# A change to a kernel

A Trainium2 kernel in Tile. Each change is traced through the code before it is run; then its result is given, and at the end why.

## The inputs

From the reference program:

~~~python
D_MODEL = 1024
BATCH = 1
SEQ = 512
DEPTH = 1
CHUNK = 64
GDN_HEADS = 4
GDN_DK = 128
GDN_DV = 128
CONV_W = 4
GLA_HEADS = 4
GLA_DK = 64
GLA_DV = 128
GLA_RANK = 16
GLA_NORMALIZER = 16.0
HGRN_HEADS = 4
HGRN_EXPAND = 128
HGRN_DV = 128
LB_FLOOR = 1e-30
N_EXPERTS = 16
N_GROUPS = 4
EXPERTS_PER_GROUP = N_EXPERTS // N_GROUPS
TOP_K = 2
D_FF = 256
ALPHA = (2.0 * DEPTH) ** 0.25
BETA = (8.0 * DEPTH) ** -0.25
LN_EPS = 1e-5
RMS_EPS = 1e-6
GDN_QK = GDN_HEADS * GDN_DK
GDN_V = GDN_HEADS * GDN_DV
GLA_QK = GLA_HEADS * GLA_DK
GLA_V = GLA_HEADS * GLA_DV
HGRN_QK = HGRN_HEADS * HGRN_EXPAND
HGRN_V = HGRN_HEADS * HGRN_DV
SPLIT_SIZES = (GDN_QK, GDN_QK, GDN_V, GDN_HEADS, GDN_HEADS, GDN_V,
               GLA_QK, GLA_QK, GLA_V, GLA_RANK, GLA_V,
               HGRN_QK, HGRN_QK, HGRN_V, HGRN_V,
               D_MODEL, D_MODEL, D_MODEL)
SPLIT_POINTS = tuple(int(v) for v in np.cumsum(SPLIT_SIZES)[:-1])
IN_WIDTH = int(sum(SPLIT_SIZES))
~~~

The reference program's inputs, by name, type and shape:

~~~text
x: float32 [1, 512, 1024]
ln0_g: float32 [1024]
ln0_b: float32 [1024]
w_in: float32 [1, 1024, 8728]
gdn_conv: float32 [1, 4, 1536]
gdn_a_log: float32 [1, 4]
gdn_dt_bias: float32 [1, 4]
gdn_norm: float32 [1, 128]
gla_w2: float32 [1, 16, 256]
gla_b2: float32 [1, 256]
gla_norm: float32 [1, 128]
hgrn_lb_logits: float32 [1, 512]
hgrn_norm: float32 [1, 128]
w_br_a: float32 [1, 512, 1024]
w_br_b: float32 [1, 512, 1024]
w_br_c: float32 [1, 512, 1024]
w_out: float32 [1, 1024, 1024]
ln1_g: float32 [1, 1024]
ln1_b: float32 [1, 1024]
w_router: float32 [1024, 16]
router_bias: float32 [16]
w_gate: float32 [1, 16, 1024, 256]
w_up: float32 [1, 16, 1024, 256]
w_down: float32 [1, 16, 256, 1024]
ln2_g: float32 [1, 1024]
ln2_b: float32 [1, 1024]
~~~

## The kernel

This version passes the check below. Parts that the changes do not touch are left out, as marked.

~~~python
import math
from collections import deque
from contextlib import ExitStack
import concourse.bass as bass
import concourse.tile as tile
from concourse import mybir
from concourse._compat import with_exitstack
F32 = mybir.dt.float32
F32R = mybir.dt.float32r
BF = mybir.dt.bfloat16
I32 = mybir.dt.int32
U8 = mybir.dt.uint8
AF = mybir.ActivationFunctionType
ALU = mybir.AluOpType
PSUM = bass.MemoryType.PSUM
DRAM = bass.MemoryType.DRAM
P = 128
T = 512
NT = T // P
D = 1024
KD = D // P
H = 4
ALPHA = 2.0 ** 0.25
LN_EPS = 1e-5
RMS_EPS = 1e-6
LB_FLOOR = 1e-30
AQ, AK, AV, ABT, ADT, AG = 0, 512, 1024, 1536, 1540, 1544
BQ, BK, BV, BLR, BG = 2056, 2312, 2568, 3080, 3096
CQ, CF, CI, CG = 3608, 4120, 4632, 5144
MA, MB, MC = 5656, 6680, 7704
INW = 8728
# ... lines 32 to 37 left out
):
    nc = tc.nc
    V, S, G, TE = nc.vector, nc.scalar, nc.gpsimd, nc.tensor
    def dram(a, off, ap):
        return bass.AP(tensor=a.tensor, offset=a.offset + off, ap=ap)
    scrp = ctx.enter_context(tc.tile_pool(name="scrp", bufs=1))
    const = ctx.enter_context(tc.tile_pool(name="const", bufs=1))
    sm = ctx.enter_context(tc.tile_pool(name="sm", bufs=2))
    dr = ctx.enter_context(tc.tile_pool(name="dr", bufs=1, space=DRAM))
    tiles, owner = {}, {}
    freed = {F32: deque(), F32R: deque()}
    class Pages:
        def __init__(self, name, n, dt, side="left"):
            self.ctx, self.dt = ExitStack(), dt
            pool = self.ctx.enter_context(tc.tile_pool(name=name, bufs=1, side=side, reuse_waits="tile"))
# ... lines 53 to 68 left out
    def new(shape, dt=F32, last=False, long=False, at=None):
        f = freed[dt]
        i = f[-1] if last else next(i for i in f if i[0] == (at or i[0]) and not (long and i[0] in ("fy", "fo")))
        f.remove(i)
        a = view(i, shape, dt)
        owner[id(a)] = (i, dt, a)
        return a
    def drop(*aps):
        for a in aps:
            i, dt, _ = owner.pop(id(a))
            freed[dt].append(i)
    class Ring:
        def __init__(self, n, dt=F32, last=False):
            self.pages = [new((P, D), dt, last=last) for _ in range(n)]
# ... lines 83 to 87 left out
        def drop(self):
            drop(*self.pages)
    pp = ctx.enter_context(tc.tile_pool(name="pp", bufs=4, space=PSUM))
    pm = ctx.enter_context(tc.tile_pool(name="pm", bufs=4, space=PSUM))
# ... lines 92 to 95 left out
    def scr():
        return scrp.tile([P, T], F32, name="scr", tag="scr", bufs=4)
# ... lines 98 to 100 left out
    ctx.enter_context(tc.tile_pool(name="pad", bufs=1, side="right")).tile([P, 120], F32, name="pad")
    rh = Pages("rh", 8, F32R, side="right")
    stp = [new((P, 4, 2, P)) for _ in range(2)]
    def flat(a):
        return a.rearrange("p a b -> p (a b)")
    def pin(ins):
        return tc.keep_in_program_order(ins)
    class Pinned:
        def __init__(self, eng):
            self.eng = eng
        def __getattr__(self, name):
            f = getattr(self.eng, name)
            return lambda *a, **k: pin(f(*a, **k))
    def pst(pool, shape=(P, T)):
        return pool.tile(list(shape), F32, name="ps")
    xv = x.rearrange("b (n p) d -> (b n) p d", p=P)
    if True:
        vrow = new((P, P))
        nc.scalar.dma_start(vrow[0:8], dram(ln0_g, 0, [[P, 8], [1, P]]))
        nc.scalar.dma_start(vrow[8:16], dram(ln0_b, 0, [[P, 8], [1, P]]))
        nc.scalar.dma_start(vrow[16:64], dram(gdn_conv, 0, [[P, 48], [1, P]]))
# ... lines 122 to 128 stand in the diff
        G.affine_select(out=ident, in_=ident, pattern=[[-1, P]], compare_op=ALU.not_equal,
                        fill=1.0, base=0, channel_multiplier=1)
        def cols(a, n, name):
            t = const.tile([P, n], F32, name=name)
            with tc.issue_after(started.ins):
                nc.scalar.dma_start(t, dram(a, 0, [[1, P], [P, n]]))
            return t
        def rsqrt(src, n, eps, scale, nm="rs", V=V):
            a = sm.tile([P, 4, n], F32, name=nm, bufs=2)
            r = sm.tile([P, n], F32, name=nm + "o", bufs=3)
            v, y, t = a[:, 0], a[:, 1], a[:, 2]
            V.tensor_scalar(v, src, scale, eps, op0=ALU.mult, op1=ALU.add)
            V.tensor_scalar(y.bitcast(I32), v.bitcast(I32), 1, None, op0=ALU.logical_shift_right)
            V.tensor_scalar(y.bitcast(I32), y.bitcast(I32), -1.0, float(0x5f3759df), op0=ALU.mult, op1=ALU.add)
            V.tensor_scalar(v, v, -0.5, None, op0=ALU.mult)
            for i in range(3):
                o = r if i == 2 else y
                if n == 1:
                    V.tensor_scalar(t, y, y, v, op0=ALU.mult, op1=ALU.mult)
                else:
                    V.tensor_mul(t, y, y)
                    V.tensor_mul(t, t, v)
                V.scalar_tensor_tensor(o, t, 1.5, y, op0=ALU.add, op1=ALU.mult)
# ... lines 152 to 213 stand in the diff
            hk, lk = hT[0][k // 2][:, k % 2], hT[1][k // 2][:, k % 2]
            started = X.activation(hf, pk[k], AF.Identity, bias=b0[:, k:k + 1], scale=g0[:, k:k + 1])
            if k % 3 < 2:
                W.tensor_copy(hk, hf)
# ... lines 218 to 226 stand in the diff
        G.affine_select(out=U, in_=ones, pattern=[[1, P]], compare_op=ALU.is_ge,
                        fill=0.0, base=0, channel_multiplier=-1)
        masks = new((P, 8, P))
        LS = masks[:, 7]
        G.affine_select(out=LS, in_=ones, pattern=[[-1, P]], compare_op=ALU.is_gt,
                        fill=0.0, base=0, channel_multiplier=1)
        lmask, cmask = {}, {}
        behind = G.tensor_copy(nr0[:, NT - 1, 4:5], hT[1][KD // 2 - 1][:, 1, 0:1].bitcast(F32))
        with tc.issue_after(behind.ins):
            for si, s in enumerate((2, 4, 8, 16, 32, 64, 128)):
# ... lines 237 to 240 left out
                G.affine_select(out=v, in_=v, pattern=[[-s, P // s], [0, hf]], compare_op=ALU.is_ge,
                                fill=0.0, base=0, channel_multiplier=1)
                G.affine_select(out=v, in_=v, pattern=[[s, P // s], [0, hf]], compare_op=ALU.is_ge,
                                fill=0.0, base=hf - 1, channel_multiplier=-1)
                lmask[s] = lm
            for s in lmask:
                cm = const.tile([P, 64], U8, name=f"cm{s}")
# ... lines 248 to 251 left out
            for u in range(0, P, 32):
                b = slice(u, u + 32)
                G.tensor_copy(cmk[b, 0], ident[b, b])
                G.tensor_copy(cmk[b, 1:6], masks[b, 0:5, b])
    drop(*xt, vrow)
    def split(src, h=None, l=None, pinned=False, V=V):
        shp = list(src.shape)
        a = whs(shp, F32R) if h is None else h
        b = wls(shp, F32R) if l is None else l
        S.copy(a, src)
        i = V.tensor_sub(b, src, a.bitcast(F32))
        if pinned:
            pin(i)
        return a, b
    def w_half(a, row, col, stride):
        raw = raws((P, 4, 256))
        nc.sync.dma_start(raw, dram(a, row * stride + col, [[stride, P], [stride * P, 4], [1, 256]]))
        with tc.issue_after(started.ins):
            return split(raw)
    def mm3(ps, w, h, k0, k1, start=True, stop=True):
        for k in range(k0, k1):
            TE.matmul(ps, w(0, k), h(0, k), start=start and k == k0, stop=False)
            TE.matmul(ps, w(0, k), h(1, k), start=False, stop=False)
            last = TE.matmul(ps, w(1, k), h(0, k), start=False, stop=stop and k == k1 - 1)
        return last
    def pairs(t, sl=slice(0, T)):
# ... lines 278 to 289 stand in the diff
                yield
    def tm_steps(col, consume):
        ps = [pst(pp), pst(pp)]
        for u in range(2):
            w = w_half(w_in, 512 * u, col, INW)
            for n in range(NT):
                mm3(ps[n // 2][:, (n % 2) * 256:(n % 2) * 256 + 256], pairs(hT, slice(n * P, (n + 1) * P)),
                    seg(w, slice(0, 256)), 4 * u, 4 * u + 4, u == 0 and n % 2 == 0, u == 1 and n % 2 == 1)
                if u and n % 2:
                    for i in (n - 1, n):
                        consume(i, ps[i // 2][:, (i % 2) * 256:(i % 2) * 256 + 256])
                yield
    def proj_cm(col, consume):
        for _ in cm_steps(col, consume):
            pass
    class Filler:
        def __init__(self):
            self.q, self.begun = deque(), None
        def add(self, steps):
            self.q.append(steps)
            return steps
        def __call__(self, n, spare=0):
            while n and self.q:
                if self.q[0] is not self.begun and len(freed[F32]) < spare:
                    return
                self.begun = self.q[0]
                try:
                    next(self.q[0])
                    n -= 1
                except StopIteration:
                    self.q.popleft()
        def until(self, steps):
            while steps in self.q:
                self(1)
    fill = Filler()
# ... lines 325 to 331 stand in the diff
        else:
            with tc.issue_after(act[0].ins):
                i = f()
        act[0] = i
        return i
    def exp_ln():
        after(lambda: S.preload_act_table_set("natural_log_exp_and_others"))
    def sigm(dst, src):
        V.tensor_scalar(dst, src, -1.0, 88.0, op0=ALU.mult, op1=ALU.min)
        S.activation(dst, dst, AF.Exp)
        S.activation(dst, dst, AF.Ln, bias=1.0)
        S.activation(dst, dst, AF.Exp, scale=-1.0)
    def conv_to(dst, base, table):
        def f(c, ps):
            y = scr()
            j0 = base + c
            S.activation(y, ps, AF.Copy, scale=convw[:, 3, j0:j0 + 1])
            for j in (2, 1, 0):
                sh = 3 - j
                V.scalar_tensor_tensor(y[:, sh:], ps[:, :T - sh], convw[:, j, j0:j0 + 1],
                                       y[:, sh:], op0=ALU.mult, op1=ALU.add)
            if table:
                after(lambda: S.activation(dst[:, c], y, AF.Silu))
            else:
                sigm(dst[:, c], y)
                V.tensor_mul(dst[:, c], dst[:, c], y)
        return f
# ... lines 359 to 436 stand in the diff
            return sm.tile([P, n], F32, name="sa" + nm)
        def four(f):
            for q in range(NL // 4):
                f(slice(4 * q, 4 * q + 4), [(c, 4 * q + c, slice(c * P, (c + 1) * P)) for c in range(4)])
        gsel = new((P, NL, P))
        gated = G.tensor_mul(gsel, bcol(gd, NL), brow(LS, NL))
        dec = new((P, NL, P))
        def f(qs, cs):
            ps = pst(pm)
            for c, i, sl in cs:
                TE.matmul(ps[:, sl], gsel[:, i], U, start=True, stop=True)
            after(lambda: S.activation(flat(dec[:, qs]), ps, AF.Exp))
            G.tensor_mul(dec[:, qs], dec[:, qs], brow(U, 4))
# ... lines 450 to 457 stand in the diff
                ps = pst(pm)
                for c, i, sl in cs:
                    TE.transpose(ps[:, sl], src[:, i], ident)
                if ss is not None:
                    for c, i, sl in cs:
                        sq = sm.tile([P, P], F32, name="sq", tag="sq", bufs=2)
                        S.activation(sq, ps[:, sl], AF.Square, accum_out=ss[:, i:i + 1])
                if dst is not None:
# ... lines 466 to 487 stand in the diff
                    TE.matmul(ps[:, sl], kb[:, i], rhs[:, i], start=True, stop=True)
                for c, i, sl in cs:
# ... lines 490 to 499 stand in the diff
        Mc, Ec, Dc, Gc = (cp[:, j] for j in range(4))
        mc = new((P, 4, NL, 32))
        for u in B32:
            EN.tensor_copy(Mc[u], Mt[u, :, u])
        mk = lambda j: cmk[:, j][:, None, :].to_broadcast([P, NL, 32])
        with tc.issue_after(gated.ins):
            G.memset(Gc, 0.0)
        V.tensor_mul(Ec, Mc, mk(1))
# ... lines 508 to 511 left out
        for li, s in enumerate((4, 8, 16, 32)):
# ... lines 513 to 518 left out
            ps = pst(pm, (P, NL, 16))
            tiny(ps, mc[:, li], hv(Dc)[:, :, :, 0])
            S.copy(hv(Gc)[:, :, :, 0], half(ps))
            fill(3, 8)
            ps = pst(pm, (P, NL, 16))
# ... lines 524 to 527 left out
            fill(3, 8)
            yield
        E, Gl, Dm = (new((P, NL, P)) for _ in range(3))
        with tc.issue_after(gated.ins):
# ... lines 532 to 534 left out
        for s in (64, 128):
            def blocks(qs, cs):
                hf = s // 2
                bl = [(slice(u, u + hf), slice(u + hf, u + s)) for u in range(0, P, s)]
                ps = pst(pm, (P, 4, hf))
                for c, i, sl in cs:
                    for u, v in bl:
                        TE.matmul(ps[v, c], Mt[u, i, v], Dc[u, i] if s == 64 else Dm[u, i, u], start=True, stop=True)
                for u, v in bl:
                    S.copy(Gl[v, qs, u], ps[v])
                fill(3, 8)
                ps = pst(pm, (P, 4, hf))
                for c, i, sl in cs:
                    for u, v in bl:
                        TE.matmul(ps[u, c], Gl[v, i, u], E[v, i, v], start=True, stop=True)
                for u, v in bl:
                    V.tensor_scalar(E[u, qs, v], ps[u], -1.0, None, op0=ALU.mult)
                if s < P:
                    ps = pst(pm, (P, 4, s))
                    for c, i, sl in cs:
                        TE.transpose(ps[:s, c], E[:s, i, :s], ident[:s, :s])
                    S.copy(Dm[:s, qs, :s], ps[:s])
# ... lines 557 to 562 stand in the diff
            V.tensor_mul(Es[:, qs], E[:, qs], bcol(ne[:, qs], 4))
            ps = pst(pm)
            for c, i, sl in cs:
                TE.matmul(ps[:, sl], ktok[:, i], Es[:, i], start=True, stop=True)
            S.copy(flat(WT[:, qs]), ps)
        four(f)
        drop(Es)
        G.tensor_mul(ktok, ktok, bcol(ksc, NL))
        yield
        oA = new((P, NL, P), long=True)
        St = None
        W2 = 2 * P
        hs = [(h, slice(h * P, (h + 1) * P)) for h in range(2)]
        for n in range(NT):
            psz = pst(pm)
            for h, sl in hs:
                i = h * NT + n
                TE.matmul(psz[:, sl], E[:, i], vtok[:, i], start=True, stop=n == 0)
# ... lines 581 to 583 left out
            S.copy(flat(z), psz[:, :W2])
            pso = pst(pm)
            if n:
                for h, sl in hs:
                    TE.matmul(pso[:, W2 + h * P:W2 + (h + 1) * P], qb[:, h * NT + n], St[:, h], start=True, stop=True)
            if n < NT - 1:
# ... lines 590 to 597 left out
                else:
                    S.copy(flat(Sn), psz[:, W2:])
            for h, sl in hs:
                TE.matmul(pso[:, sl], at[:, h * NT + n], z[:, h], start=True, stop=True)
            for h, sl in hs:
                i = h * NT + n
                S.activation(oA[:, i], pso[:, sl], AF.Copy, scale=qs0[:, i:i + 1])
                if n:
                    V.scalar_tensor_tensor(oA[:, i], pso[:, W2 + h * P:W2 + (h + 1) * P], qs1[:, i:i + 1],
                                           oA[:, i], op0=ALU.mult, op1=ALU.add)
            if n < NT - 1:
                St = Sn
# ... lines 610 to 629 stand in the diff
        q = new((P, 2, T))
        r.append(q)
        def query(c, ps):
            t = scr()
            sigm(t, ps)
            V.scalar_tensor_tensor(q[:, c], ps, 128.0 ** -0.5, t, op0=ALU.mult, op1=ALU.mult)
        yield from cm_steps(CQ + 256 * g, query)
    def c_forget(g, r):
        k, la = (new((P, 2, T)) for _ in range(2))
        r += [k, la]
        def forget(c, ps):
            t = [scr() for _ in range(2)]
            h = 2 * g + c
            S.activation(t[0], ps, AF.Abs)
            S.activation(t[0], t[0], AF.Exp, scale=-1.0)
            S.activation(t[0], t[0], AF.Ln, bias=1.0)
            V.scalar_tensor_tensor(t[1], ps, 0.0, t[0], op0=ALU.max, op1=ALU.add)
            V.scalar_tensor_tensor(t[0], ps, 0.0, t[0], op0=ALU.min, op1=ALU.subtract)
            S.activation(t[1], t[1], AF.Exp, scale=-1.0)
            V.tensor_scalar(k[:, c], t[1], lbt[:, 3, h:h + 1], None, op0=ALU.mult)
            V.tensor_scalar(t[1], t[0], lbt[:, 4, h:h + 1], lbt[:, 2, h:h + 1], op0=ALU.add, op1=ALU.min)
            V.tensor_scalar(t[0], t[0], lbt[:, 4, h:h + 1], lbt[:, 2, h:h + 1], op0=ALU.add, op1=ALU.max)
            V.tensor_sub(t[1], t[1], t[0])
            S.activation(t[1], t[1], AF.Exp)
            S.activation(t[1], t[1], AF.Ln, bias=1.0)
            V.tensor_add(la[:, c], t[0], t[1])
        yield from cm_steps(CF + 256 * g, forget)
    def value(col, r):
        v = new((P, NT, 256))
        r.append(v)
        yield from tm_steps(col, put_tm(v))
    def heads(vs):
        return [v[:, :, i * P:(i + 1) * P] for v in vs for i in range(2)]
    def b_proj(r):
# ... lines 664 to 675 stand in the diff
            S.activation(t[1], t[1], AF.Exp, scale=-1.0)
            S.activation(t[1], t[1], AF.Ln, bias=1.0)
            V.scalar_tensor_tensor(t[0], t[0], 0.0, t[1], op0=ALU.min, op1=ALU.subtract)
            V.tensor_scalar(la[:, g], t[0], 1.0 / 16.0, None, op0=ALU.mult)
        drop(sml)
        yield from cm_steps(BK, lambda c, ps: S.copy(k[:, c], ps))
        yield from cm_steps(BQ, lambda c, ps: S.activation(q[:, c], ps, AF.Copy, scale=64.0 ** -0.5))
    def diag(nm, q, k, la, values, pair):
        NH = 4 if pair else 2
        tl = lambda a: a.rearrange("p a (n t) -> p (a n) t", t=P)
        qb, kb, lb = tl(q), tl(k), tl(la)
        rows = (lambda h: slice(64 * (h % 2), 64 * (h % 2) + 64)) if pair else (lambda h: slice(0, P))
# ... lines 688 to 690 left out
        for a in range(2):
            kq = scr()
            V.tensor_mul(kq, k[:, a], q[:, a])
            for h in (2 * a, 2 * a + 1) if pair else (a,):
                ps = pst(pm)
                TE.matmul(ps, ones[rows(h)], kq[rows(h)], start=True, stop=True)
                V.tensor_mul(atv(h), ps.rearrange("p (a b) -> p a b", b=P), brow(ident, NT))
        R = new((P, NL, P))
# ... lines 699 to 701 left out
        if pair:
            qp = [new((P, NL, 2, 64))]
            qt = qp * 2
            G.memset(qp[0], 0.0)
        else:
            qp = [new((P, 2, NL, 64))]
            qt = [qp[0][:, i] for i in range(2)]
        es = Ring(2)
        yield
        for li, s in enumerate((2, 4, 8, 16, 32, 64, 128)):
# ... lines 712 to 714 left out
            Pv, Rv, qv, kv = sp(lb), sp(R), sp(qb), sp(kb)
            ee = es((P, 2, NL * 64))
            e = ee[:, 0].rearrange("p (b w) -> p b w", w=hf)
            S.activation(e, Pv[:, :, 1], AF.Exp)
            qd = qt[li % 2]
            if pair:
                for u in range(2):
                    r = slice(64 * u, 64 * u + 64)
                    V.tensor_mul(qd[r, :, u].rearrange("p t (b w) -> p t b w", w=hf),
                                 qb[r].rearrange("p t (b two w) -> p t b two w", two=2, w=hf)[:, :, :, 1],
                                 e[r].rearrange("p (t b) w -> p t b w", t=NL))
            else:
                V.tensor_mul(qd.rearrange("p t (b w) -> p (t b) w", w=hf), qv[:, :, 1], e)
# ... lines 728 to 747 left out
            else:
                ps = pst(pm, (P, NL, 64))
                if s > 32:
                    for u in range(0, P, s):
                        js, cs = slice(u, u + hf), slice(u // 2, u // 2 + hf)
# ... lines 753 to 769 left out
        ks = new((P, NL, P))
# ... lines 771 to 775 left out
        for st, _ in values:
            fill.until(st)
        vp = [v for _, r in values for v in r]
# ... lines 779 to 811 left out
    def later(steps, *a):
        r = []
        return fill.add(steps(*a, r)), r
    def weave(a, b=None, lead=0, more=0):
        res, live, i = [None, None], [a, b] if b else [a], 0
# ... lines 817 to 829 left out
    def gate(col, r):
        t = new((P, NT, 256), long=True)
        r.append(t)
        yield from tm_steps(col, put_tm(t))
    def finish(o, gt, ncol):
        ss = sm.tile([P, NL], F32, name="fss")
        for i in range(NL):
            sq = sm.tile([P, P], F32, name="sq", tag="sq", bufs=2)
            S.activation(sq, o[:, i], AF.Square, accum_out=ss[:, i:i + 1])
        r = rsqrt(ss, NL, RMS_EPS, 1.0 / P)
# ... lines 840 to 843 left out
        hi, lo = new((P, 2, T), F32R, at="ro"), new((P, 2, T), F32R, at="ro")
        for h in range(2):
            ps = pst(pm)
            for n in range(NT):
                TE.transpose(ps[:, n * P:(n + 1) * P], o[:, h * NT + n], ident)
            t = scr()
            S.activation(t, ps, AF.Copy, scale=ncol)
            V.tensor_copy(hi[:, h], t)
            V.tensor_sub(lo[:, h], t, hi[:, h].bitcast(F32))
        drop(o, gt)
        return hi, lo
    def branch(bi, o, gt, nrm, mcol, wb):
        ncol = cols(nrm, 1, f"nrm{bi}")
        for t in gt:
            after(lambda: S.activation(flat(t), flat(t), AF.Silu))
        r = [finish(o[g], gt[g], ncol) for g in range(2)]
        oT = ([a for a, _ in r], [b for _, b in r])
        for s in range(4):
            if bi == 0:
                y.append(new((P, 2, T)))
            wb_ = w_half(wb, 0, 256 * s, D)
            def merge(c, ps):
                sg = scr()
                S.activation(sg, ps, AF.Sigmoid)
                ps = pst(pm)
                mm3(ps, seg(wb_, slice(c * P, (c + 1) * P)), pairs(oT), 0, 4)
# ... lines 870 to 874 left out
            proj_cm(mcol + 256 * s, merge)
            if bi == 2:
                h, l = split(y[s], new((P, 2, T), F32R, at="ry"), new((P, 2, T), F32R, at="ry"))
                drop(y[s])
                yT[0].append(h)
                yT[1].append(l)
        drop(*oT[0], *oT[1])
    def ap1():
# ... lines 883 to 891 stand in the diff
    f0 = later(c_forget, 0)
    q0 = later(c_query, 0)
    vC0 = later(value, CI)
# ... lines 895 to 901 stand in the diff
        next(mA)
        fill(2, 8)
    fill.until(q0[0])
    oA1, oC0 = weave(mA, diag("C0", *q0[1], *f0[1], [vC0], False), 0, 4)
    drop(masks)
    oA = [oA0, oA1]
    fill.until(f1[0])
    fB = later(b_proj)
    vB = [later(value, BV + 256 * g) for g in range(2)]
    oC1, _ = weave(diag("C1", *q1[1], *f1[1], [vC1], False), more=4)
    oC = oC0 + oC1
    fill.until(fB[0])
    gC = [later(gate, CG + 256 * g) for g in range(2)]
    gB = [later(gate, BG + 256 * g) for g in range(2)]
    oB, _ = weave(diag("B", *fB[1], vB, True), more=4)
    for st, _ in gC + gB:
        fill.until(st)
    gA, gC, gB = ([t for _, r in g for t in r] for g in (gA, gC, gB))
    drop(*stp)
# ... lines 921 to 924 left out
    branch(0, oA, gA, gdn_norm, MA, w_br_a)
    y2d = dr.tile([2 * T, D], F32, name="y2d")
    zero = new((P, D))
    G.memset(zero, 0.0)
    for n in range(NT):
        nc.scalar.dma_start(y2d[T + n * P:T + (n + 1) * P], zero)
    drop(zero)
    branch(1, oC, gC, hgrn_norm, MC, w_br_c)
    g1, b1 = cols(ln1_g, KD, "g1"), cols(ln1_b, KD, "b1")
# ... lines 934 to 936 left out
    h1d = dr.tile([T, D], F32, name="h1d")
    wr = scr()[:, :KD * E].rearrange("p (k e) -> p k e", e=E)
    nc.scalar.dma_start(wr, dram(w_router, 0, [[E, P], [E * P, KD], [1, E]]))
    gwr = const.tile([P, KD, E], F32, name="gwr")
    V.tensor_mul(gwr, wr, g1[:, :, None].to_broadcast([P, KD, E]))
    V.tensor_mul(wr, wr, b1[:, :, None].to_broadcast([P, KD, E]))
    kw = sm.tile([P, 2, E], F32, name="kw")
    for i, a in enumerate((gwr, wr)):
        V.tensor_reduce(kw[:, i], a.rearrange("p k e -> p e k"), axis=mybir.AxisListType.X, op=ALU.add)
    ps = pst(pm)
    TE.matmul(ps[:, :2 * E], ones, flat(kw), start=True, stop=True)
    gb = const.tile([P, 2, E], F32, name="gb")
    V.tensor_copy(flat(gb), ps[:, :2 * E])
    sgw, bwr = gb[:, 0], gb[:, 1]
    rb = bcast(router_bias, E, "rb")
    SUb = const.tile([P, P], BF, name="SUb")
    pin(V.tensor_sub(SUb, U, ident))
    pj = const.tile([P, 1], I32, name="pj")
    G.iota(pj, pattern=[[0, 1]], base=0, channel_multiplier=1)
    fi = sm.tile([P, P], I32, name="fi", tag="sq", bufs=2)
    G.iota(fi, pattern=[[1, P]], base=0, channel_multiplier=0)
    slot = const.tile([P, P], F32, name="slot")
# ... lines 959 to 983 left out
    def wo_unit(ch, u, *hl):
        raw = raws((P, 2, T))
# ... lines 986 to 988 left out
    G.tensor_scalar(b0r, b0r, ALPHA, None, op0=ALU.mult)
# ... lines 990 to 994 left out
        V.scalar_tensor_tensor(t, t, ALPHA, g0r, op0=ALU.mult, op1=ALU.mult)
# ... lines 996 to 1000 left out
    raws = Ring(4)
    for t in (whs, wls):
        t.i += 1
    def ln1(n):
        t = ah[n]
        st = sm.tile([P, 2, 6], F32, name="bst1", bufs=4)
        mv = sm.tile([P, 4], F32, name="mv1", bufs=4)
        m, nm = mv[:, 0:1], mv[:, 2:3]
        l16 = U[:E] if n % 2 else ga.rearrange("p a h n -> p (a h n)")[:E]
        r = []
        W = Pinned(V) if n == NT - 1 else V
        def half(c, psw):
            cs = slice(c * T, (c + 1) * T)
# ... lines 1014 to 1035 left out
        def scores():
            if n < NT - 1:
                TE.transpose(psl[0][:, n * E:(n + 1) * E], l16, ident[:E, :E])
            W.bn_aggr(mv[:, 0:2], flat(st))
            W.tensor_scalar(nm, m, -1.0, None, op0=ALU.mult)
            if n == NT - 1:
                S.activation(t[:, 256:], t[:, 256:], AF.Identity, bias=nm)
                G.tensor_mul(t[:, 256:], t[:, 256:], g1r[:, 256:])
                W.scalar_tensor_tensor(t[:, :256], t[:, :256], m, g1r[:, :256], op0=ALU.subtract, op1=ALU.mult)
            r.append(rsqrt(mv[:, 1:2], 1, LN_EPS, 1.0, nm="rs1", V=W))
            W.tensor_mul(mv[:, 3:4], nm, r[0])
            lg = sm.tile([P, 3, E], F32, name="lg", tag="lg", bufs=2)
            W.scalar_tensor_tensor(lg[:, 0], sgw, mv[:, 3:4], bwr, op0=ALU.mult, op1=ALU.add)
            nl = 2 if n == NT - 1 else 1
            for c in range(nl):
                W.scalar_tensor_tensor(lg[:, c + 1], psl[c][:, n * E:(n + 1) * E], r[0], lg[:, c], op0=ALU.mult, op1=ALU.add)
            act[0] = S.activation(sco[:, n], lg[:, nl], AF.Sigmoid)
            if n == NT - 1:
                W.scalar_tensor_tensor(t[:, :256], t[:, :256], r[0], b1r[:, :256], op0=ALU.mult, op1=ALU.add)
# ... lines 1055 to 1067 left out
    def choose(n0, n1, V):
# ... lines 1069 to 1102 left out
        later = rc[:, n0:n1, :, 2].rearrange("p m (g e) -> p m g e", e=4)
# ... lines 1104 to 1118 left out
        ps = pst(pm)
# ... lines 1120 to 1129 left out
    psw = [pst(pp) for _ in range(NT)]
# ... lines 1131 to 1139 left out
    TE = Pinned(nc.tensor)
    for n in range(NT):
        ps = pst(pp)
# ... lines 1143 to 1154 left out
    for _ in lns[3][1](1):
        pass
    TE = nc.tensor
    half, logits, scores, rows = lns[3]
# ... lines 1159 to 1168 left out
    xTs, whs, wls = Ring(4, F32R), Ring(3, F32R), Ring(3, F32R)
# ... lines 1170 to 1172 left out
    raws = Ring(len(freed[F32]))
# ... lines 1174 to 1176 left out
    def slots(es, pv, cv, gi, si, wi, mid=None, V=V):
        m = len(es)
        ps, psw = pst(pm), pst(pm)
# ... lines 1180 to 1209 left out
    def weights(e):
        r = []
        for u in range(6):
            raw = raws((P, 2, T))
# ... lines 1214 to 1220 left out
    def ex_in(xg):
        xT = [xTs((P, KD, P), F32R), xTs((P, KD, P), F32R)]
        for q in range(2):
# ... lines 1224 to 1226 left out
            qs = slice(4 * q, 4 * q + 4)
# ... lines 1228 to 1230 left out
    def ex_up(xT, raw, pinned=False, e=0):
        ps = pst(pp)
# ... lines 1233 to 1236 left out
    def ex_down(ps, raw, wcol, sidx_col, m=2 * T, e=0):
# ... lines 1238 to 1240 left out
        ps = pst(pm)
# ... lines 1242 to 1248 left out
        ps = [pst(pp), pst(pp)]
# ... lines 1250 to 1276 left out
    ps = pst(pp)
# ... lines 1278 to 1284 left out
        ps = ex_up(xT, wts, pinned=e == 0, e=e)
# ... lines 1286 to 1336 left out
    W = Pinned(V)
# ... lines 1338 to 1342 left out
        W.scalar_tensor_tensor(t, t, 1.0, y2[n], op0=ALU.mult, op1=ALU.add, accum_out=su[:, 0, n:n + 1])
# ... lines 1344 to 1357 left out
    def store(n, cs=slice(0, D)):
# ... lines 1359 to 1389 left out
def kernel(**inputs):
# ... lines 1391 to 1397 left out
    for name in _INS:
        a = _np.ascontiguousarray(inputs[name])
        arrays[f"in_{name}_dram"] = a
        args.append(nc.dram_tensor(f"in_{name}_dram", a.shape, _mybir.dt.from_np(a.dtype), kind="ExternalInput").ap())
    for i, (shape, dtype) in enumerate(_OUTS):
        dt = _mybir.dt.from_np(_np.dtype(dtype))
        args.append(nc.dram_tensor(f"out_{i}_dram", shape, dt, kind="ExternalOutput").ap())
# ... lines 1405 to 1408 left out
~~~

## The check

Each version is built for the chip and then run in the instruction-level simulator with its race detector on. The run must end, and the outputs must be finite and agree with the reference within bounds. A version can fail by a data race, a semaphore race, a deadlock, NaN or inf, wrong values, a read of memory that it has not written, or a refusal by the build. The simulator fills memory that was never written with NaN and refuses most reads of bytes that still belong to an earlier tile. Tile gives a tile its slot at its first write; tiles of one tag take their slots in the order in which the code first writes them, while other ready work may be reordered; a deadlock over slots is found when the kernel is built.

## Change 1, to the kernel above

~~~diff
--- before.py
+++ after.py
@@ -122,7 +122,7 @@
         xt = []
         for n in range(NT):
             t = new((P, D))
-            nc.sync.dma_start(t, xv[n])
+            pin(nc.sync.dma_start(t, xv[n]))
             xt.append(t)
         ident = const.tile([P, P], F32, name="ident")
         G.memset(ident, 0.0)
@@ -152,62 +152,78 @@
             return r
         raws, whs, wls = Ring(3), Ring(3, F32R), Ring(3, F32R)
         S.preload_act_table_set("natural_log_exp_and_others")
-        W, X, TP = Pinned(V), Pinned(S), Pinned(TE)
+        W, X, TP, GP, Y = (Pinned(e) for e in (V, S, TE, G, nc.sync))
         onb = const.tile([P, P], BF, name="onb")
         W.memset(onb, 1.0)
         eps0 = sm.tile([P, 1], F32, name="eps0", bufs=1)
         W.memset(eps0, LN_EPS)
-        def warm(ps, n):
+        LW = 280
+        k3 = [(j, list(range(3 * j, min(3 * j + 3, KD)))) for j in range(3)]
+        lead = []
+        for j, ks in k3:
+            raw = raws((P, 3, 288))
+            for c, col, w in ((0, BLR, 16), (16, ABT, 264)):
+                Y.dma_start(raw[:, :len(ks), c:c + w],
+                            dram(w_in, 3 * j * P * INW + col, [[INW, P], [INW * P, len(ks)], [1, w]]))
+            lead.append([t[:, :len(ks), :LW] for t in (raw, whs((P, 3, 288), F32R), wls((P, 3, 288), F32R))])
+        alog, dtb = (const.tile([P, H], F32, name=nm) for nm in ("alog", "dtb"))
+        for t, a in ((alog, gdn_a_log), (dtb, gdn_dt_bias)):
+            Y.dma_start(t, dram(a, 0, [[0, P], [1, H]]))
+        lbt = const.tile([P, 6, H], F32, name="lbt")
+        Y.dma_start(lbt[:, 0], dram(hgrn_lb_logits, 0, [[1, P], [P, H]]))
+        def warm(n):
             for _ in range(n):
-                TP.matmul(ps.rearrange("p (a b) -> p a b", b=P), onb, onb[:, None, :].to_broadcast([P, NT, P]),
+                TP.matmul(psw.rearrange("p (a b) -> p a b", b=P), onb, onb[:, None, :].to_broadcast([P, NT, P]),
                           start=True, stop=True)
         psw = pst(pm)
-        warm(psw, 20)
-        ps = pst(pm)
-        TP.transpose(ps[:, :64], vrow[0:64], ident[0:64, 0:64])
+        warm(19)
+        TP.transpose(psw[:, :64], vrow[0:64], ident[0:64, 0:64])
         vcol = const.tile([P, 64], F32, name="vcol")
-        X.copy(vcol, ps[:, :64])
         g0, b0 = vcol[:, 0:8], vcol[:, 8:16]
         convw = vcol[:, 16:64].rearrange("p (t c) -> p t c", c=12)
         mr0 = const.tile([P, NT, 2], F32, name="mr0")
         st0 = sm.tile([P, NT, 2, 6], F32, name="bst0", tag="lg", bufs=2)
-        nr0 = sm.tile([P, NT, 16], F32, name="nr0", bufs=1)
+        nr0 = sm.tile([P, NT, 24], F32, name="nr0", bufs=1)
         pk = [pst(pp) for _ in range(4)] + [pst(pm) for _ in range(4)]
-        SPLIT = 640
+        part = lambda n: (mr0[:, n, 0:1], mr0[:, n, 1:2], *(nr0[:, n, i:i + 1] for i in range(4)))
         def stats0(n):
+            m, v, y, h, t, nr = part(n)
             for i in range(2):
                 W.bn_stats(st0[:, n, i], xt[n][:, i * 512:(i + 1) * 512])
             W.bn_aggr(mr0[:, n], flat(st0[:, n]))
-            m, v, (y, h, nm) = mr0[:, n, 0:1], mr0[:, n, 1:2], (nr0[:, n, i:i + 1] for i in range(3))
+            GP.tensor_scalar(h, v, -0.5, -0.5 * LN_EPS, op0=ALU.mult, op1=ALU.add)
+        def root0(n):
+            m, v, y, h, t, nr = part(n)
             X.activation(y, v, AF.Ln, bias=eps0)
             X.activation(y, y, AF.Exp, scale=-0.5)
-            W.tensor_scalar(h, v, -0.5, -0.5 * LN_EPS, op0=ALU.mult, op1=ALU.add)
-        def norm0(n):
-            m, r, (y, h, nm) = mr0[:, n, 0:1], mr0[:, n, 1:2], (nr0[:, n, i:i + 1] for i in range(3))
-            t, nr = nr0[:, n, 3:4], nr0[:, n, 2:3]
-            W.tensor_scalar(t, y, y, h, op0=ALU.mult, op1=ALU.mult)
-            W.scalar_tensor_tensor(r, t, 1.5, y, op0=ALU.add, op1=ALU.mult)
-            c = SPLIT if n == NT - 1 else 256
-            W.scalar_tensor_tensor(nr, m, -1.0, r, op0=ALU.mult, op1=ALU.mult)
-            W.tensor_scalar(xt[n][:, :c], xt[n][:, :c], m, r, op0=ALU.subtract, op1=ALU.mult)
-            X.activation(xt[n][:, c:], xt[n][:, c:], AF.Identity, bias=nr, scale=r)
-            for k in range(KD):
+            GP.tensor_scalar(t, y, y, h, op0=ALU.mult, op1=ALU.mult)
+            GP.tensor_scalar(v, t, 1.5, y, op0=ALU.add, op1=ALU.mult)
+            if n < 2:
+                GP.tensor_scalar(nr, m, -1.0, v, op0=ALU.mult, op1=ALU.mult)
+        def norm0(n, eng, c0=0, c1=D):
+            m, r, y, h, t, nr = part(n)
+            cs = slice(c0, c1)
+            if eng is X:
+                X.activation(xt[n][:, cs], xt[n][:, cs], AF.Identity, bias=nr, scale=r)
+            else:
+                W.tensor_scalar(xt[n][:, cs], xt[n][:, cs], m, r, op0=ALU.subtract, op1=ALU.mult)
+            for k in range(c0 // P, c1 // P):
                 TP.transpose(pk[k][:, n * P:(n + 1) * P], xt[n][:, k * P:(k + 1) * P], ident)
-        wp = []
-        for u in range(2):
-            raw = raws((P, 4, 256))
-            nc.sync.dma_start(raw, dram(w_in, 512 * u * INW + AK, [[INW, P], [INW * P, 4], [1, 256]]))
-            wp.append((raw, whs((P, 4, 256)), wls((P, 4, 256))))
-        stats0(0)
-        stats0(1)
-        norm0(0)
-        stats0(2)
-        norm0(1)
-        stats0(3)
-        norm0(2)
-        X.copy(wp[0][1], wp[0][0])
-        norm0(3)
-        W.tensor_sub(wp[0][2], wp[0][0], wp[0][1].bitcast(F32))
+        for n in range(NT):
+            stats0(n)
+        root0(0)
+        root0(1)
+        X.copy(vcol, psw[:, :64])
+        norm0(0, X)
+        root0(2)
+        norm0(1, X, 0, T)
+        root0(3)
+        norm0(1, X, T)
+        norm0(2, W)
+        X.copy(lead[0][1], lead[0][0])
+        norm0(3, W, 0, T)
+        norm0(3, W, T)
+        W.tensor_sub(lead[0][2], lead[0][0], lead[0][1].bitcast(F32))
         hT = [[new((P, 2, T), F32R, at="rh") for k in range(KD // 2)] for b in range(2)]
         for k in range(KD):
             hf = scr()
@@ -218,9 +234,10 @@
             else:
                 started = X.activation(hk, pk[k], AF.Identity, bias=b0[:, k:k + 1], scale=g0[:, k:k + 1])
             split0 = W.tensor_sub(lk, hf, hk.bitcast(F32))
-            if k == 2:
-                X.copy(wp[1][1], wp[1][0])
-                W.tensor_sub(wp[1][2], wp[1][0], wp[1][1].bitcast(F32))
+            if k in (1, 4):
+                raw, h, l = lead[1 + k // 4]
+                X.copy(h, raw)
+                W.tensor_sub(l, raw, h.bitcast(F32))
         ones = const.tile([P, P], F32, name="ones")
         G.memset(ones, 1.0)
         U = const.tile([P, P], F32, name="U")
@@ -278,12 +295,12 @@
         return lambda b, k: t[b][k // 2][:, k % 2, sl]
     def seg(w, sl):
         return lambda b, k: w[b][:, k % 4, sl]
-    def cm_steps(col, consume, by_k=False):
+    def cm_steps(col, consume):
         ps = [pst(pp), pst(pp)]
         for u in range(2):
-            w = wp[u][1:] if by_k else w_half(w_in, 512 * u, col, INW)
+            w = w_half(w_in, 512 * u, col, INW)
             ck = [(c, k) for c in range(2) for k in (4 * u, 4 * u + 2)]
-            for c, k in sorted(ck, key=lambda a: a[1]) if by_k else ck:
+            for c, k in ck:
                 mm3(ps[c], seg(w, slice(c * P, (c + 1) * P)), pairs(hT), k, k + 2, k == 0, k == 6)
                 if k == 6:
                     consume(c, ps[c])
@@ -325,7 +342,7 @@
     NL = 2 * NT
     bcol = lambda a, n, m=P: a[:, :, None].to_broadcast([P, n, m])
     brow = lambda a, n: a[:, None, :].to_broadcast([P, n, a.shape[1]])
-    act = [None]
+    act = [started]
     def after(f):
         if act[0] is None:
             i = f()
@@ -359,78 +376,78 @@
     def a_proj(g, col, base, table, r):
         t = new((P, 2, T))
         r.append(t)
-        yield from cm_steps(col + 256 * g, conv_to(t, base + 2 * g, table), g == 0 and col == AK)
+        yield from cm_steps(col + 256 * g, conv_to(t, base + 2 * g, table))
     A_COLS = (AK, 4), (AQ, 0), (AV, 8)
     akqv = [[], []]
-    for cb in A_COLS:
-        for _ in a_proj(0, *cb, True, akqv[0]):
-            pass
-    sw = raws((P, KD, 48))
-    G.memset(sw, 0.0)
-    nc.scalar.dma_start(sw[:, :, 0:8], dram(w_in, ABT, [[INW, P], [INW * P, KD], [1, 8]]))
-    nc.scalar.dma_start(sw[:, :, 32:48], dram(w_in, BLR, [[INW, P], [INW * P, KD], [1, 16]]))
-    swh = whs((P, KD, 48), F32R)
-    swl = wls((P, KD, 48), F32R)
-    V.tensor_copy(swh, sw)
-    V.tensor_sub(swl, sw, swh.bitcast(F32))
-    ps = pst(pp)
-    mm3(ps[:48], lambda b, k: (swh, swl)[b][:, k], pairs(hT), 0, KD)
+    gA0 = new((P, NT, 256), long=True)
     sml = new((P, D))
-    small = sml[0:48, 0:T]
-    V.tensor_copy(small, ps[:48])
-    psb = pst(pm)
+    small = sml[0:16, 0:T]
+    bl = sml[:, 768:768 + NT * 24].rearrange("p (n c) -> p n c", c=24)
+    ps = [pst(pp) for _ in range(NT)]
+    for k in range(KD):
+        for n in range(NT):
+            ns = slice(n * P, (n + 1) * P)
+            mm3(ps[n][:, :LW], pairs(hT, ns), lambda b, k: lead[k // 3][1 + b][:, k % 3], k, k + 1, k == 0, k == KD - 1)
     for n in range(NT):
-        TE.transpose(psb[:, n * 8:(n + 1) * 8], small[0:8, n * P:(n + 1) * P], ident[0:8, 0:8])
-    bd = const.tile([P, NT, 8], F32, name="bd")
-    V.tensor_copy(bd.rearrange("p n c -> p (n c)"), psb[:, :NT * 8])
+        V.tensor_copy(bl[:, n], ps[n][:, 0:24])
+    for n in range(NT):
+        S.copy(gA0[:, n], ps[n][:, 24:LW])
     def bcast(a, n, name):
         t = const.tile([P, n], F32, name=name)
         with tc.issue_after(started.ins):
             nc.scalar.dma_start(t, dram(a, 0, [[0, P], [1, n]]))
         return t
-    alog = bcast(gdn_a_log, H, "alog")
-    dtb = bcast(gdn_dt_bias, H, "dtb")
     ga = const.tile([P, 8, H, NT], F32, name="ga")
     beta = const.tile([P, H * NT], F32, name="beta")
     gdec = const.tile([P, H * NT], F32, name="gdec")
-    xb = bd.rearrange("p n c -> p c n")[:, 0:4]
-    xd = bd.rearrange("p n c -> p c n")[:, 4:8]
+    xb = bl.rearrange("p n c -> p c n")[:, 16:20]
+    xd = bl.rearrange("p n c -> p c n")[:, 20:24]
     hb = lambda a: a[:, :, None].to_broadcast([P, H, NT])
     f2 = lambda a: a.rearrange("p h n -> p (h n)")
-    exp_ln()
     V.tensor_scalar(ga[:, 0], xb, 0.0, None, op0=ALU.min)
-    S.activation(ga[:, 1], xb, AF.Abs)
-    S.activation(ga[:, 1], ga[:, 1], AF.Exp, scale=-1.0)
-    S.activation(ga[:, 0], ga[:, 0], AF.Exp)
+    after(lambda: S.activation(ga[:, 1], xb, AF.Abs))
+    after(lambda: S.activation(ga[:, 1], ga[:, 1], AF.Exp, scale=-1.0))
+    after(lambda: S.activation(ga[:, 0], ga[:, 0], AF.Exp))
     V.tensor_scalar(ga[:, 1], ga[:, 1], 1.0, None, op0=ALU.add)
     V.reciprocal(ga[:, 1], ga[:, 1])
     V.tensor_mul(beta, f2(ga[:, 0]), f2(ga[:, 1]))
-    S.activation(alog, alog, AF.Exp)
+    after(lambda: S.activation(alog, alog, AF.Exp))
     V.tensor_add(ga[:, 2], xd, hb(dtb))
-    S.activation(ga[:, 3], ga[:, 2], AF.Abs)
-    S.activation(ga[:, 3], ga[:, 3], AF.Exp, scale=-1.0)
+    after(lambda: S.activation(ga[:, 3], ga[:, 2], AF.Abs))
+    after(lambda: S.activation(ga[:, 3], ga[:, 3], AF.Exp, scale=-1.0))
     V.tensor_scalar(ga[:, 4], ga[:, 3], 1.0, None, op0=ALU.add)
     V.tensor_scalar(ga[:, 5], ga[:, 4], -1.0, None, op0=ALU.add)
     V.tensor_sub(ga[:, 5], ga[:, 3], ga[:, 5])
     V.reciprocal(ga[:, 6], ga[:, 4])
     V.tensor_mul(ga[:, 5], ga[:, 5], ga[:, 6])
-    S.activation(ga[:, 4], ga[:, 4], AF.Ln)
+    after(lambda: S.activation(ga[:, 4], ga[:, 4], AF.Ln))
     V.tensor_add(ga[:, 5], ga[:, 5], ga[:, 4])
     V.scalar_tensor_tensor(ga[:, 5], ga[:, 2], 0.0, ga[:, 5], op0=ALU.max, op1=ALU.add)
     V.tensor_mul(ga[:, 6], ga[:, 5], hb(alog))
     V.tensor_scalar(gdec, f2(ga[:, 6]), -1.0, None, op0=ALU.mult)
+    with tc.issue_after(split0.ins):
+        V.tensor_sub(lbt[:, 1], lbt[:, 0], lbt[:, 0])
+    after(lambda: S.activation(lbt[:, 1], lbt[:, 1], AF.Exp))
+    V.reciprocal(lbt[:, 2], lbt[:, 1])
+    V.tensor_mul(lbt[:, 1], lbt[:, 1], lbt[:, 2])
+    V.tensor_sub(lbt[:, 1], lbt[:, 1], lbt[:, 1])
+    V.tensor_scalar(lbt[:, 1], lbt[:, 1], 0.0, 1.0, op0=ALU.max, op1=ALU.min)
+    V.tensor_scalar(lbt[:, 2], lbt[:, 1], LB_FLOOR, 2.0 ** 60, op0=ALU.max, op1=ALU.mult)
+    after(lambda: S.activation(lbt[:, 2], lbt[:, 2], AF.Ln))
+    V.tensor_scalar(lbt[:, 2], lbt[:, 2], -60.0 * math.log(2.0), None, op0=ALU.add)
+    V.tensor_scalar(lbt[:, 3], lbt[:, 1], -1.0, 1.0, op0=ALU.mult, op1=ALU.add)
+    after(lambda: S.activation(lbt[:, 4], lbt[:, 3], AF.Ln))
     ecum = const.tile([P, H * NT], F32, name="ecum")
     elast = const.tile([P, H * NT], F32, name="elast")
     nec = const.tile([P, H * NT], F32, name="nec")
     ps = pst(pm)
     TE.matmul(ps[:, 0:16], U, gdec, start=True, stop=True)
     TE.matmul(ps[:, 16:32], ones, gdec, start=True, stop=True)
-    S.activation(ecum, ps[:, 0:16], AF.Exp)
-    S.activation(elast, ps[:, 16:32], AF.Exp)
+    after(lambda: S.activation(ecum, ps[:, 0:16], AF.Exp))
+    after(lambda: S.activation(elast, ps[:, 16:32], AF.Exp))
     V.tensor_scalar(nec, ecum, -1.0, None, op0=ALU.mult)
-    def mixer_a(g):
-        kp, qp, vp = akqv[g]
-        kb, qb, vb = (t.rearrange("p h (n t) -> p (h n) t", t=P) for t in akqv[g])
+    def mixer_a(g, wait=()):
+        by_tile = lambda t: t.rearrange("p h (n t) -> p (h n) t", t=P)
         gs = slice(NL * g, NL * g + NL)
         gd, bt, ec, el, ne = (a[:, gs] for a in (gdec, beta, ecum, elast, nec))
         def st(nm, n=NL):
@@ -450,8 +467,9 @@
         four(f)
         drop(gsel)
         yield
+        kp = akqv[g][0]
+        kb = by_tile(kp)
         ktok = new((P, NL, P))
-        vtok = new((P, NL, P))
         ssk, ssq, bpr, rin, qs0, qs1 = (st(n) for n in ("ssk", "ssq", "bpr", "rin", "qs0", "qs1"))
         def tok(src, ss, dst):
             def f(qs, cs):
@@ -466,22 +484,14 @@
                     dst(qs, ps)
             four(f)
         tok(kb, ssk, lambda qs, ps: S.copy(flat(ktok[:, qs]), ps))
-        tok(qb, ssq, None)
         yield
         rk = rsqrt(ssk, NL, RMS_EPS, 1.0)
-        rq = rsqrt(ssq, NL, RMS_EPS, 1.0)
         V.scalar_tensor_tensor(rin, ssk, RMS_EPS, rk, op0=ALU.add, op1=ALU.mult)
         V.tensor_mul(bpr, rk, rk)
         V.tensor_mul(bpr, bpr, bt)
-        V.tensor_scalar(qs0, rq, 128.0 ** -0.5, None, op0=ALU.mult)
-        V.tensor_mul(qs1, qs0, ec)
-        tok(vb, None, lambda qs, ps: V.tensor_mul(vtok[:, qs], ps.rearrange("p (a b) -> p a b", b=P),
-                                                  bcol(rin[:, qs], 4)))
-        drop(vp)
-        yield
-        Mt = new((P, NL, P))
-        at = new((P, NL, P))
-        for dst, rhs in ((Mt, kb), (at, qb)):
+        ksc = st("ksc")
+        V.tensor_mul(ksc, dec[:, :, P - 1], bpr)
+        def scores(dst, rhs):
             def f(qs, cs):
                 ps = pst(pm)
                 for c, i, sl in cs:
@@ -490,10 +500,32 @@
                     V.scalar_tensor_tensor(dst[:, i], ps[:, sl], bpr[:, i:i + 1], dec[:, i],
                                            op0=ALU.mult, op1=ALU.mult)
             four(f)
+        Mt = new((P, NL, P))
+        scores(Mt, kb)
+        yield
+        qv = []
+        def queries():
+            for j in wait:
+                fill.until(j)
+            qp, vp = akqv[g][1:]
+            qb, vb = by_tile(qp), by_tile(vp)
+            tok(qb, ssq, None)
+            rq = rsqrt(ssq, NL, RMS_EPS, 1.0)
+            V.tensor_scalar(qs0, rq, 128.0 ** -0.5, None, op0=ALU.mult)
+            V.tensor_mul(qs1, qs0, ec)
             yield
-        ksc = st("ksc")
-        V.tensor_mul(ksc, dec[:, :, P - 1], bpr)
-        drop(dec, kp)
+            vtok = new((P, NL, P))
+            tok(vb, None, lambda qs, ps: V.tensor_mul(vtok[:, qs], ps.rearrange("p (a b) -> p a b", b=P),
+                                                      bcol(rin[:, qs], 4)))
+            drop(vp)
+            yield
+            at = new((P, NL, P))
+            scores(at, qb)
+            drop(dec, kp)
+            qv.extend((qp, qb, vtok, at))
+            yield
+        if not wait:
+            yield from queries()
         EN = G if g == 0 else V
         B32 = [slice(32 * u, 32 * u + 32) for u in range(4)]
         cp = new((P, 4, NL, 32))
@@ -557,6 +589,9 @@
             four(blocks)
             yield
         drop(Mt, Dm, Gl, cp, mc)
+        if wait:
+            yield from queries()
+        qp, qb, vtok, at = qv
         WT = new((P, NL, P))
         Es = new((P, NL, P))
         def f(qs, cs):
@@ -610,20 +645,6 @@
             yield
         drop(ktok, vtok, at, E, WT, qp)
         yield oA
-    lbt = const.tile([P, 6, H], F32, name="lbt")
-    with tc.issue_after(started.ins):
-        nc.scalar.dma_start(lbt[:, 0], dram(hgrn_lb_logits, 0, [[1, P], [P, H]]))
-    pin(V.tensor_sub(lbt[:, 1], lbt[:, 0], lbt[:, 0]))
-    S.activation(lbt[:, 1], lbt[:, 1], AF.Exp)
-    V.reciprocal(lbt[:, 2], lbt[:, 1])
-    V.tensor_mul(lbt[:, 1], lbt[:, 1], lbt[:, 2])
-    V.tensor_sub(lbt[:, 1], lbt[:, 1], lbt[:, 1])
-    V.tensor_scalar(lbt[:, 1], lbt[:, 1], 0.0, 1.0, op0=ALU.max, op1=ALU.min)
-    V.tensor_scalar(lbt[:, 2], lbt[:, 1], LB_FLOOR, 2.0 ** 60, op0=ALU.max, op1=ALU.mult)
-    S.activation(lbt[:, 2], lbt[:, 2], AF.Ln)
-    V.tensor_scalar(lbt[:, 2], lbt[:, 2], -60.0 * math.log(2.0), None, op0=ALU.add)
-    V.tensor_scalar(lbt[:, 3], lbt[:, 1], -1.0, 1.0, op0=ALU.mult, op1=ALU.add)
-    S.activation(lbt[:, 4], lbt[:, 3], AF.Ln)
     def put_tm(dst):
         return lambda n, ps: S.copy(dst[:, n], ps)
     def c_query(g, r):
@@ -664,12 +685,16 @@
         q, k, la = (new((P, 2, T)) for _ in range(3))
         r += [q, k, la]
         b2 = cols(gla_b2, 2, "b2")
-        w2 = sml[0:48, T:T + 256]
+        w2 = sml[0:16, T:T + 256]
         with tc.issue_after(started.ins):
-            nc.scalar.dma_start(w2[32:48], dram(gla_w2, 0, [[256, 16], [1, 256]]))
+            nc.scalar.dma_start(w2, dram(gla_w2, 0, [[256, 16], [1, 256]]))
+        ps = pst(pm)
+        for n in range(NT):
+            TE.transpose(ps[0:16, n * P:(n + 1) * P], bl[:, n, 0:16], ident)
+        V.tensor_copy(small, ps[0:16])
         for g in range(2):
             ps = pst(pm)
-            TE.matmul(ps, w2[32:48, g * P:(g + 1) * P], small[32:48], start=True, stop=True)
+            TE.matmul(ps, w2[:, g * P:(g + 1) * P], small, start=True, stop=True)
             t = [scr() for _ in range(2)]
             S.activation(t[0], ps, AF.Identity, bias=b2[:, g:g + 1])
             S.activation(t[1], t[0], AF.Abs)
@@ -883,9 +908,13 @@
         for cb in A_COLS:
             fill.add(a_proj(1, *cb, True, akqv[1]))
         return fill.q[-1]
+    qv = []
+    m0 = mixer_a(0, qv)
+    next(m0)
+    for _ in a_proj(0, *A_COLS[0], True, akqv[0]):
+        pass
+    qv += [fill.add(a_proj(0, *cb, True, akqv[0])) for cb in A_COLS[1:]]
     a1 = ap1()
-    m0 = mixer_a(0)
-    next(m0)
     oA0, _ = weave(m0, more=2)
     fill.until(a1)
     exp_ln()
@@ -895,7 +924,7 @@
     q1 = later(c_query, 1)
     f1 = later(c_forget, 1)
     vC1 = later(value, CI + 256)
-    gA = [later(gate, AG + 256 * g) for g in range(2)]
+    gA = [(None, [gA0]), later(gate, AG + 256)]
     mA = mixer_a(1)
     next(mA)
     for _ in range(8):
~~~

### Trace

**Step 1. The diff, hunk by hunk.**
- x loads: four sync DMAs become pinned.
- Prologue: `wp` goes. `lead` takes all three slots of `raws`, `whs` and `wls` as (P,3,288). `alog`, `dtb` and `lbt` load on sync. `psw` is now the only pm tile before `pk`. `nr0` widens from 16 to 24. Some small layer-norm work moves to GpSimd.
- hT loop: `lead[1]` and `lead[2]` are split at k=1 and k=4.
- `cm_steps` and `a_proj` lose `by_k`; `act` starts at `started`.
- Small projection: `sw`, `psb` and `bd` go. Four pp banks of 280 columns feed `bl` and `gA0`. The `lbt` chain moves up.
- `mixer_a`: `scores` and `queries` are split out, and `queries` is deferred when `wait` is non-empty.
- `b_proj`: transposes `bl` into `small`; `w2` moves to partitions 0–15.
- Driver: q and v of group 0 are queued; `gA[0]` is ready made.

**Step 2. Lead weights.** `k3` gives [0,1,2], [3,4,5], [6,7]. The view holds 3·288 = 864 of 1024 elements. Columns 0:16 come from BLR. Columns 16:280 come from ABT=1536 up to 1800, which is four of AB, four of DT and AG=1544..1799. Row bases are 0, 384 and 768, and the last has two k blocks, ending at row 1023. `[:, :len(ks), :LW]` with LW=280 excludes the unwritten columns 280:288 and the missing third block. All three entries are split: `lead[0]` before the hT loop, `lead[1 + 1//4]` = 1, `lead[1 + 4//4]` = 2. No operand is unwritten.

**Step 3. PSUM in the prologue.** pm has 4 slots, but `psw` plus `pk[4..7]` makes five tiles. Can `pk[7]` wait for ever? Its first write is the transpose k=7 of `norm0(0, X)`, which needs `psw` released, so it needs `X.copy(vcol, psw[:, :64])`. On ScalarE that copy follows `root0(0)` and `root0(1)`, which need bn statistics, and it precedes the activation of `norm0(0)`. On TensorE the `vrow` transpose precedes all `pk` writes. No cycle forms, and `vcol` is read before the bank is reused.

**Step 4. Layer norm scalars.** `part` returns six views: m, v, then `nr0` columns 0..3. `behind` writes column 4, so it is disjoint. GpSimd writes h = -0.5(v+eps), ScalarE writes y, GpSimd writes t = y·y·h and then v = (t+1.5)·y: the old Newton step. v is overwritten after both its readers in program order, and Tile tracks that. `nr` exists for n<2 only. The X branch runs only for n=0 and 1; the W branch uses m and r. Column ranges cover 0:1024 for each n: (1: 0–512, 512–1024), (3: likewise). All operands are SBUF, which suits GpSimd, and each core reads its own partitions.

**Step 5. The four-bank projection.** For k=0..7 and n=0..3, `mm3(..., k, k + 1, k == 0, k == KD - 1)` issues three matmuls. `start` is true only on the first at k=0 and `stop` only on the last at k=7. Do the four open groups clear one another? The Trainium skill's PSUM page says that `first_mm` clears bits over the 2 KiB bank on the written quadrants. Each `ps[n]` is its own bank and 280 fp32 is 1120 B, so no group reaches another. The stationary operand is hT for a token tile and the moving one is the weights, so the output is token by column. V and S both read `ps[n]`; Tile serializes a same-bank pair of two engines.

**Step 6. Gate values.** `xb` is `bl` columns 16:20 and `xd` 20:24, shape [P,4,NT], matching `ga[:, j]`. `small` uses `sml` columns 0:512 on 16 partitions, `w2` uses 512:768, `bl` uses 768:864: disjoint. `bd` (128 B) leaves while `nr0` grows by 128 B.

**Step 7. b_proj.** The transpose maps `bl[:, n, 0:16]` [128,16] to [16,128]. Four fill `ps[0:16]`, then `small`. The matmul has `w2` [16,128] and `small` [16,512], both starting at partition 0. `drop(sml)` comes afterwards.

**Step 8. Ring reuse.** The next `w_half` reuses slot 0 of each ring. Its first call is in `a_proj`, traced after the lead matmuls, so the overwrite is a tracked WAR. The earlier `next(m0)` uses no ring.

**Step 9. mixer_a(0).** Is `wait` empty when tested? The first `next(m0)` stops at the yield after `drop(gsel)`. `qv += [...]` mutates the same list before resumption. `akqv[0][0]` is read after that yield, when K is complete. The queue is FIFO, so q then v are appended, and `fill.until(j)` finishes both before `akqv[g][1:]`. `dec`, `kp`, `bpr` and `rin` stay alive and unmodified until `scores(at, qb)`. The inner `qv` is local and gets four items before unpacking. `ksc` is taken before `dec` is dropped. For g=1, `wait` is () and `queries` runs at once; `fill.until(a1)` came earlier.

**Step 10. Pages.** Does `gA0` exhaust them? In the inversion group 0 formerly held qp, ktok, vtok, Mt, at, cp, mc, E, Gl, Dm: ten. Now it is kp, dec, ktok, Mt, cp, mc, E, Gl, Dm with qp, vp and `gA0`: twelve. Inversion fills begin only with 8 free, and five pages drop before `queries` allocates vtok and at. For g=1 the peak stays seven. Later, `gA0` is live earlier than its gate was, one page more. The page counts and `weave` are left out, so the total cannot be formed.

**Step 11. Activation order.** `after` only adds edges to an earlier ScalarE instruction. `started` is traced before every call of `after`, so no backward edge arises. The removed `exp_ln()` is a preload; Abs, Exp and Ln follow the opening preload of that set. The ScalarE page says the back end places a load before every activation that needs one, which also covers the later Silu mixing.

**Step 12. Weighing.** No traced step fails. The riskiest new access is the fifth pm tile over `psw`, closed by `X.copy(vcol, psw[:, :64])` standing before `norm0(0, X)`. The remaining doubt is page supply with `gA0` held early, which would show as a build refusal. The forecast is a pass.

Verdict before the run: it passes the check (chance of passing: 77 in 100).

### Result

The version passed the check.

## Why change 1 passed

A near version deadlocked:

~~~text
DeadlockException: Deadlock detected!
Tile ps_205 (needed by I-240, InstMatmult from kernel.py::113) is waiting for a slot of tag 'ps' (without tag= or offset=, a tile's tag is its name) of pool 'pm' (bufs=4); all of that tag's slots are held by ps_167, ps_202, ps_203, ps_204.
If the tiles on a line above must be live at the same time, raise bufs= for their tag or give some of them another tag.
  line 1436, in kernel: with _tile.TileContext(nc) as tc:
~~~

From that version to this one:

~~~diff
--- before.py
+++ after.py
@@ -176,8 +176,7 @@
                 TP.matmul(psw.rearrange("p (a b) -> p a b", b=P), onb, onb[:, None, :].to_broadcast([P, NT, P]),
                           start=True, stop=True)
-        psw, ps = pst(pm), pst(pm)
-        warm(8)
-        TP.transpose(ps[:, :64], vrow[0:64], ident[0:64, 0:64])
-        warm(16)
+        psw = pst(pm)
+        warm(19)
+        TP.transpose(psw[:, :64], vrow[0:64], ident[0:64, 0:64])
         vcol = const.tile([P, 64], F32, name="vcol")
         g0, b0 = vcol[:, 0:8], vcol[:, 8:16]
@@ -215,8 +214,7 @@
         root0(0)
         root0(1)
+        X.copy(vcol, psw[:, :64])
         norm0(0, X)
-        warm(3)
         root0(2)
-        X.copy(vcol, ps[:, :64])
         norm0(1, X, 0, T)
         root0(3)
~~~

The easiest place to break is the handover of pool `pm`'s four slots to `pk[4..7]`. One slot is first taken by `psw`, so five tiles meet four slots, and `pk[7]` must wait until `psw` is released. Its first write is the k=7 transpose of `norm0(0, X)`. In this version every use of `psw` comes before that: `warm(19)`, the `vrow` transpose, then `X.copy(vcol, psw[:, :64])`. The copy is pinned on ScalarE ahead of `norm0(0, X)` and needs nothing from `pk`.

The near version took two tiles, `psw, ps = pst(pm), pst(pm)`, and issued `warm(3)` after `norm0(0, X)`. That last warm-up writes `psw`, so `psw` stays live until it has run. TensorE's order is pinned, so `warm(3)` stands behind the k=7 transpose, which waits for the slot that `psw` holds. The message shows `ps_205`, needed by an `InstMatmult`, waiting on `ps_167`, `ps_202`, `ps_203` and `ps_204`. Likely these are `pk[7]`, `psw` and `pk[4..6]`. The late `vcol` copy alone would not close a cycle, because it waits on no `pk` transpose.

The rule comes from the message and the check's text: four slots per tag, with slot deadlocks found at build. The pinned order comes from the code.

On a chip. No chip run of this version is shown, and a pass in the simulator leaves that open.

The trace in hindsight. The forecast was right. Step 3 decided it: five tiles for four slots, with `psw`'s last reader ahead of `norm0(0, X)` on ScalarE and its last writer ahead of all `pk` writes on TensorE. Step 10 is false where it says "For g=1 the peak stays seven". Late in the inversion qp, ktok, vtok, Mt, at, cp, mc, E, Gl and Dm are live, which is ten pages, before and after the change; seven is the count when `scores(at, qb)` runs. Step 10 also rested on left-out page counts and `weave`. The pass settles that the pages suffice at build, and in the simulator that the deferred `queries` and the early `gA0` are sound.

To carry over. When PSUM tiles of one tag outnumber its slots and the engine order is pinned, check that no use of the tile to be replaced, scratch warm-up writes included, stands behind the first write of the tile that waits for its slot, by data or by pinned order.
